# A change to a kernel

A Trainium2 kernel in raw Bass. Each change is traced through the code before it is run; then its result is given, and at the end why.

## The inputs

From the reference program:

~~~python
D_MODEL = 1024
BATCH = 1
SEQ = 256
DEPTH = 1
D_MIX = D_MODEL
ATT_HEADS = 8
ATT_HEAD_DIM = 64
ATT_WIDTH = ATT_HEADS * ATT_HEAD_DIM
DILATED_PATTERNS = ((128, 1), (512, 4), (2048, 16))
Q_BLOCK = 128
ROPE_THETA = 10000.0
GLA_HEADS = 4
GLA_KEY_DIM = 64
GLA_VAL_DIM = 128
GLA_KEY_WIDTH = GLA_HEADS * GLA_KEY_DIM
GLA_VAL_WIDTH = GLA_HEADS * GLA_VAL_DIM
GLA_GATE_RANK = 16
GLA_GATE_NORMALIZER = 16.0
GLA_CHUNK = 64
IN_SPLITS = (ATT_WIDTH, ATT_WIDTH, ATT_WIDTH, GLA_KEY_WIDTH, GLA_KEY_WIDTH,
             GLA_VAL_WIDTH, GLA_VAL_WIDTH, GLA_GATE_RANK)
D_IN = sum(IN_SPLITS)
N_EXPERTS = 32
TOP_K = 4
D_FF = D_MODEL
SWIGLU_LIMIT = 7.0
SWIGLU_ALPHA = 1.702
MOE_BLOCK = 128
NORM_EPS = 1e-6
N_MOD = 6
MLA_HEADS = 8
MLA_Q_RANK = 384
MLA_KV_RANK = 256
MLA_NOPE = 64
MLA_ROPE = 32
MLA_V = 64
ROPE_BASE = 10000.0
DIFF_HEADS = 4
DIFF_D = 64
IN_WIDTH = sum(IN_SPLITS_2)
IN_OFFSETS = tuple(int(v) for v in np.cumsum(IN_SPLITS_2)[:-1])
REL_BUCKETS = 32
IDX_DIM = 64
def setup_inputs(seed=0):
    out = dict(first_inputs(seed))
    for name, value in second_inputs(seed + 1).items():
        if name != "x":
            out[name + "_2"] = value
    for name, value in third_inputs(seed + 2).items():
        if name != "x":
            out[name + "_3"] = value
    return out
def setup_inputs(seed=0):
    import zlib
    import numpy as np
    out = dict(_drawn_inputs(seed))
    spreads = {}
    factors = {'router_b': 2.776,
     'b_gate_up': 4.908,
     'b_down': 5.831,
     'g_post_ffn': 2.838,
     'q_norm_g_2': 8.0,
     'kv_norm_g_2': 8.0,
     'lam_q1_2': 3.386,
     'lam_k1_2': 3.084,
     'lam_q2_2': 8.0,
     'lam_k2_2': 8.0,
     'diff_norm_g_2': 5.011,
     'b_gate_2': 6.204,
     'ffn1_norm_3': 4.508,
     'mix_norm_3': 4.056,
     'b_gate_3': 6.575,
     'q_norm_dsa_3': 8.0,
     'k_norm_dsa_3': 8.0,
     'q_norm_moba_3': 8.0,
     'k_norm_moba_3': 8.0,
     'ffn2_norm_3': 7.807,
     'rel_bias_3': 4.147}
    for name, (base, spread) in spreads.items():
        noise = np.random.default_rng([zlib.crc32(name.encode()), seed]).standard_normal(out[name].shape)
        drawn = base * np.exp(spread * noise) if base else spread * noise
        out[name] = __import__('jax').numpy.asarray(drawn.astype(out[name].dtype))
    for name, factor in factors.items():
        out[name] = (out[name] * factor).astype(out[name].dtype)
    return out
~~~

## The kernel

This version passes the check below. Parts that the changes do not touch are left out, as marked.

~~~python
import math
from contextlib import ExitStack
import numpy as np
import concourse.bass as bass
from concourse import mybir
P = 128
D = 1024
S = 256
TT = S // P
KD = D // P
NEG = -1.0e30
TAKEN = -3.0e38
N_EXP, TOP_K, F_MOE = 32, 4, 1024
CAP = P
F_FFN = 2816
# ... lines 16 to 21 stand in the diff
MLA_QK = MLA_NOPE + MLA_ROPE
DSA_TOPK = 64
ALPHA = 2.0 ** 0.25
LAM_INIT = 0.8 - 0.6 * math.exp(-0.3 * 0)
RAW = 4
MOE_SLOTS = 6
PARTS = 4
VECS = 3
LOW_AHEAD = 1
TILE = 1024
FFN_TILES = 6
FFN_STEPS = F_FFN // GLU
FFN_PAIRS = (FFN_STEPS - 1) // 2
MOE_TILES = 24
NO_ROW = 2 ** 20
GEMM_BANKS = 4
MOD_TILES = 32
MOD_BANK = [2, 3, 2, 6, 7, 6, 7, 6]
MOD_SLOTS = 4
DIL_FILL = [4, 4, 2, 2, 2, 2, 2, 2, 2, 1, 1]
LOOKAHEAD = 2
ALU = mybir.AluOpType
ACT = mybir.ActivationFunctionType
AX = mybir.AxisListType.X
F32 = mybir.dt.float32
F32R = mybir.dt.float32r
I32 = mybir.dt.int32
U32 = mybir.dt.uint32
def shape_constants():
# ... lines 51 to 61 left out
    before = t[:, None] < t[None, :]
# ... lines 63 to 71 left out
    parts = {
        "ident": np.eye(P), "lnc": lnc, "causal": causal, "upto": upto, "same": same, "chunk": chunk,
        "before": before, "ones": np.ones((P, P)), "ramp": np.tile(np.arange(P), (P, 1)),
        "ramp32": np.tile(np.arange(N_EXP), (P, 1)), "cos1": cos1, "sin1": sin1, "cos2": cos2, "sin2": sin2,
        "half": np.full((P, 1), -0.5), "sevens": np.tile([7.0, 7.0 * 1.702], (P, 1)), "pick": pick,
# ... lines 77 to 96 left out
        self.n, self.kts, self.cols, self.loads, self.landed = n, kts, cols, loads, landed
class Block:
    def __init__(self, col, cols, tiles):
        self.col, self.cols, self.tiles = col, cols, tiles
def build(nc, I, out):
    ctx = ExitStack()
    with ctx:
        sb = lambda name, shape, dt=F32: ctx.enter_context(nc.sbuf_tensor(name, shape, dt))
# ... lines 105 to 110 left out
        w_hi = sb("w_hi", [P, PARTS, TILE], F32R)
        w_lo = sb("w_lo", [P, PARTS, TILE], F32R)
        arena = sb("arena", [P, 10888])
        X = sb("X", [P, TT, D])
        HTh = sb("HTh", [P, KD, S], F32R)
        HTl = sb("HTl", [P, KD, S], F32R)
# ... lines 117 to 119 left out
        H = sb("H", [P, TT, D])
        QT = sb("QT", [P, KD, S])
        KT = sb("KT", [P, KD, S])
        MIX = sb("MIX", [P, TT, D])
# ... lines 124 to 136 left out
        NM = sb("NM", [P, 4, 2])
        LS = sb("LS", [P, 4, 2])
        RL = sb("RL", [P, 2])
        MISC = sb("MISC", [P, 64])
# ... lines 141 to 146 stand in the diff
        SELB = sb("SELB", [P, P], F32R)
        bank = [ctx.enter_context(nc.psum_tensor(f"bank{i}", [P, 512], F32)) for i in range(8)]
        def tab(name):
            a, n = TABLE_AT[name]
            return TAB[:, a:a + n]
        ident = tab("ident")
# ... lines 153 to 158 left out
        def arena_at(a, *shape):
            n = int(np.prod(shape))
            v = arena[:, a:a + n]
            if len(shape) == 2:
                return v.rearrange("p (a b) -> p a b", a=shape[0])
            if len(shape) == 3:
                return v.rearrange("p (a b c) -> p a b c", a=shape[0], b=shape[1])
            return v
        tiles = []
# ... lines 168 to 173 left out
        def product(w, inner, cols, block=512):
            kts = inner // P
            blocks = []
            for c in range(0, cols, block):
                n = min(block, cols - c)
                most = min(kts, TILE // n)
                mine = []
                for k in range(0, kts, most):
                    m = min(most, kts - k)
                    src = w[k * P:(k + m) * P, c:c + n].rearrange("(k p) n -> p k n", p=P)
                    mine.append(tile(m, n, [(0, n, src)]))
                blocks.append(Block(c, n, mine))
            return blocks
# ... lines 187 to 196 left out
        G = {}
        vecs = []
        vec_at = {}
        order = []
        def plan_product(name, blocks):
            G[name] = blocks
            for b in blocks:
                order.extend(("tile", t) for t in b.tiles)
# ... lines 205 to 208 left out
        def plan_mods(first, last):
            order.extend(("mod", t) for t in range(first, last))
        order.extend(("first", j) for j in range(2))
        order.append(("tables", None))
        order.extend(("first", j) for j in range(2, 4))
        plan_vec("b_mod1", I["b_mod"][0:1, D:2 * D])
# ... lines 215 to 229 stand in the diff
        order.extend(out1_late)
        plan_product("router", product(I["router_w"][0], D, N_EXP))
        order.append(("moe_bias", None))
# ... lines 233 to 275 left out
        lo_done = sem("lo_done")
        tile_used = sem("tile_used")
        first_half = sem("first_half_of_tokens")
        unit_done = sem("unit_done")
        unit_read = sem("unit_read")
# ... lines 281 to 284 left out
        mod_read = sem("mod_read")
# ... lines 286 to 289 left out
        rows_read = sem("rows_read")
# ... lines 291 to 300 left out
        E = sem
        MOD = [MIX[:, 0, :], MIX[:, 1, :]] + [arena_at(D * i, D) for i in range(4)]
        PROJ1 = arena_at(4 * D, TT, IN1)
# ... lines 304 to 312 left out
        def small(name, n, src=None):
            if name not in small_at:
                a = sum(m for _, m, _ in small_at.values())
                small_at[name] = (a, n, src)
            a, n, _ = small_at[name]
            return SMALL[:, a:a + n]
# ... lines 319 to 342 left out
        def into(buf, base, dv, heads, step=2):
# ... lines 344 to 366 left out
        KL = H[:, :, 512:768]
        GT = KT[:, 2:6, :]
        ATTM = PR[:, 0:2, :]
        STATE = PT[:, :, :].rearrange("p a b -> p (a b)").rearrange("p (n m e) -> p n m e", n=4, m=2)
# ... lines 371 to 377 stand in the diff
        BROWS = arena_at(MO, 2 * F_MOE)
        GL = arena_at(MO + 2048, F_MOE)
        SG = arena_at(MO + 3072, F_MOE)
        AV = arena_at(MO + 4096, F_MOE)
# ... lines 382 to 390 left out
        RT = QT[:, 4, 0:64].rearrange("p (t e) -> p t e", t=2)
        TOPF2 = QT[:, 4, 96:112].rearrange("p (t j) -> p t j", t=TT)
        TOPV2 = QT[:, 4, 112:128].rearrange("p (t j) -> p t j", t=TT)
        TOPI2 = QT[:, 4, 128:144].rearrange("p (t j) -> p t j", t=TT).bitcast(U32)
        PAIR_AT, PAIR_OVER = QT[:, 4, 144:152], QT[:, 4, 152:160]
        PAIR_V = QT[:, 4, 160:176].rearrange("p (s i) -> p s i", s=2)
# ... lines 397 to 402 stand in the diff
        ROW_OUT, ROW_IN = (QT[:, 7, 96 * i:96 * i + N_COLS].bitcast(U32) for i in range(2))
        NOW_IN, NOW_OUT = (QT[:, 7, 200 + i:201 + i].bitcast(U32) for i in range(2))
        BDOWN = KT[0:32, 0:4, :].rearrange("p a b -> p (a b)")
# ... lines 406 to 418 left out
        m_landed = [sem(f"moe_landed{i}") for i in range(MOE_SLOTS)]
        m_hi = sem("moe_hi")
        m_lo = sem("moe_lo")
        m_used = sem("moe_tile_used")
        m_glu_read = sem("moe_glu_read")
        m_lin_read = sem("moe_lin_read")
# ... lines 425 to 428 left out
        m_gather = sem("moe_gather")
        m_xhi = sem("moe_x_hi")
        m_xlo = sem("moe_x_lo")
        m_sig = sem("moe_sigmoid")
        m_act = sem("moe_act")
        m_tr = sem("moe_act_turned")
        m_ahi = sem("moe_act_hi")
        m_alo = sem("moe_act_lo")
# ... lines 437 to 441 left out
        def moe_raw(t):
            return moe_slot(t // 2)[:, TILE * (t % 2):TILE * (t % 2 + 1)]
        def moe_used(it, t):
# ... lines 445 to 452 stand in the diff
        pows_before = []
        group_of = []
        @block.tensor
        def _(pe):
            unit = [0]
            group = [0]
            outs = [0]
            rows = [0]
# ... lines 461 to 465 left out
            def parts(n, j, cols):
                c = slice(j * cols, (j + 1) * cols)
                return w_hi[:, n % PARTS, c], w_lo[:, n % PARTS, c]
            def gemm(name, tts=TT, kt0=0, rows_of=None, tail=False):
                for b in G[name]:
                    kt_all = sum(t.kts for t in b.tiles)
                    lead = rows_of is not None and b is G[name][0]
                    if lead or tail and b is G[name][-1]:
                        at = {}
                        for tt in range(TT):
                            u = unit[0] + tt
                            if u >= GEMM_BANKS:
                                pe.wait_ge(unit_read, u - GEMM_BANKS + 1)
# ... lines 479 to 516 left out
            def turn(tiles):
                for i in range(0, len(tiles), 4):
                    g = group[0]
                    if g >= 2:
                        pe.wait_ge(turned_read, g - 1)
                    for j, src in enumerate(tiles[i:i + 4]):
                        w = src.shape[1]
                        mm = pe.transpose(bank[4 + g % 2][0:w, P * j:P * (j + 1)], src, ident)
                    mm.then_inc(turned, 1)
                    group[0] += 1
            def turned_all():
                pe.wait_ge(turned_read, group[0])
# ... lines 529 to 542 left out
            def turn_half(buf, ready, tt):
                if ready is not None:
                    pe.wait_ge(E(ready), tt + 1)
                turn_split([buf[:, tt, P * k:P * (k + 1)] for k in range(KD)], False)
                return rows[0] - 2
            def next_unit():
                u = unit[0]
                if u >= GEMM_BANKS:
                    pe.wait_ge(unit_read, u - GEMM_BANKS + 1)
                unit[0] += 1
                return bank[u % GEMM_BANKS]
# ... lines 554 to 556 left out
            def mods(n):
                for m in range(mod[0], mod[0] + n):
                    b, k, t = m // KD, m % KD, m // 2
                    earlier = [i for i in range(b) if MOD_BANK[i] == MOD_BANK[b]]
                    if k == 0 and earlier:
                        pe.wait_ge(mod_read, earlier[-1] + 1)
                    if m % 2 == 0:
                        pe.wait_ge(mod_landed[t % MOD_SLOTS], 16 * (t // MOD_SLOTS + 1))
                    mm = pe.matmul(bank[MOD_BANK[b]][:, :], spread_c(k), mod_slot(t)[:, k % 2, :], start=(k == 0), stop=(k == KD - 1))
                    if m % 2 == 1:
                        mm.then_inc(mod_used, 1)
                mod[0] += n
# ... lines 569 to 618 left out
            for n in range(4):
                b = next_unit()
                for k in range(KD):
                    if k % 4 == 0:
                        pe.wait_ge(E(f"mod_first{2 * n + k // 4}"), 16)
                    mm = pe.matmul(b[:, :], spread_c(k), FIRST[2 * n + k // 4][:, k % 4, :], start=(k == 0), stop=(k == KD - 1))
                mm.then_inc(unit_done, 1)
# ... lines 626 to 645 stand in the diff
                pe.matmul(b[:, 0:256], tab("upto"), LA[:, tt, :], start=True, stop=True)
                pe.matmul(b[:, 256:512], tab("same"), LA[:, tt, :], start=True, stop=True).then_inc(unit_done, 1)
            b = next_unit()
# ... lines 649 to 652 left out
            mm.then_inc(unit_done, 1)
# ... lines 654 to 657 left out
            for tt in range(TT):
                for par in range(2):
# ... lines 660 to 664 left out
                    mm.then_inc(unit_done, 1)
            for some in ((0, 2), (1,)):
                b = next_unit()
                for c in some:
                    tt, r = c // 2, HD * (c % 2)
                    for h in range(4):
                        o = HD * (h % 2)
                        mm = pe.matmul(b[o:o + HD, 256 * tt + P * (h // 2):256 * tt + P * (h // 2 + 1)],
# ... lines 673 to 679 stand in the diff
                for h in range(4):
                    mm = pe.matmul(b[:, P * h:P * (h + 1)], ATTM[:, tt, P * h:P * (h + 1)],
                                   PROJ1[:, tt, 2048 + P * h:2048 + P * (h + 1)], start=True, stop=True)
                mm.then_inc(unit_done, 1)
                for par in range(2):
# ... lines 685 to 689 left out
                            mm = pe.matmul(b[HD * c:HD * (c + 1), P * m:P * (m + 1)], GT[r:r + HD, m, n * HD:(n + 1) * HD],
                                           STATE[r:r + HD, n, m, :], start=True, stop=True)
                    mm.then_inc(unit_done, 1)
# ... lines 693 to 701 stand in the diff
            pe.matmul(b[:, 32:64], tab("ones"), MASKS[:, 0, :], start=True, stop=False)
# ... lines 703 to 709 stand in the diff
                pe.wait_ge(E("pair_rows"), i // TOP_K + 1)
                mm = pe.matmul(b[:, 0:2 * N_EXP], PAIR_ROW[:, i, :], PAIR_COL[:, i, :, :].rearrange("p s e -> p (s e)"),
                               start=(i == 0), stop=(i == pairs - 1))
            mm.then_inc(unit_done, 1)
            pe.wait_ge(unit_read, unit[0])
# ... lines 715 to 718 left out
            def turn_rows_in(half):
# ... lines 720 to 722 left out
                mm.then_inc(m_gather, 1)
            pe.wait_ge(E("zeroed"), 1)
            zero_bank(bank[0], True, True)
            zero_bank(bank[1], True, True).then_inc(E("moe_begun"), 1)
# ... lines 727 to 733 stand in the diff
            pe.wait_ge(m_xlo, 1)
            turn_rows_in(1)
            pe.wait_ge(E("moe_bias_rest"), 1)
            pe.wait_ge(E("moe_bias_low"), 1)
            pe.wait_ge(E("n_pass"), 1)
            n_pass = pe.value_load(NPASS[0:1, 0:1], min_val=1, max_val=2)
            with pe.Fori(0, n_pass) as ps:
                with pe.Fori(0, N_EXP) as ex:
                    it = ps * N_EXP + ex
                    def up_block(b):
                        acc = bank[2 + b]
                        if b % 2 == 0:
                            pe.wait_ge(m_glu_read, it * 2 + b // 2 + 1)
                        else:
                            pe.wait_ge(m_lin_read, it * 2 + b // 2 + 1)
                        pe.matmul(acc[:, :], SELB[:, :], BHL[:, 512 * b:512 * (b + 1)], start=True, stop=False)
                        for i in range(4):
                            t = 4 * b + i
                            if b == 0 and i == 2:
                                pe.wait_ge(m_xlo, it * 2 + 2)
                            pe.wait_ge(m_lo, it * MOE_TILES + t + 1)
# ... lines 755 to 757 left out
                            mm.then_inc(m_used, 1)
                    def down_tiles(first, last):
                        for t in range(first, last):
                            half, n, i = (t - 16) // 4, (t - 16) // 2 % 2, t % 2
# ... lines 762 to 801 left out
            def ffn(name, src, ready):
# ... lines 803 to 842 left out
                def down_half(n, i, tt, last):
                    c = slice(tt * P, (tt + 1) * P)
                    for k in range(2):
                        wh, wl = parts(n + i, k, 512)
# ... lines 847 to 929 left out
        def _(dve):
            steps = [0]
            units = [0]
# ... lines 933 to 939 left out
            def step(ins):
                steps[0] += 1
                ins.then_inc(chain, 1)
                dve.wait_ge(chain, steps[0])
            def mark(ins, name):
                ins.then_inc(E(name), 1)
                dve.wait_ge(E(name), 1)
            def signal(name):
                dve.sem_inc(E(name), 1)
            def unit():
                alone[0] += 1
                dve.wait_ge(unit_done, alone[0])
                units[0] += 1
                return bank[(units[0] - 1) % GEMM_BANKS]
# ... lines 954 to 958 left out
            def split_to(n):
                for i in range(split[0], n):
                    low(i, i + 1)
                split[0] = max(split[0], n)
# ... lines 963 to 968 left out
            def gemm(name, put, tts=TT, then={}, tail=None):
                def read(b):
                    for tt in range(tts):
                        if tail is not None and b is G[name][-1] and tt == 0:
                            wait_half()
                        else:
                            dve.wait_ge(tile_used, b.tiles[-1].n + 1)
                        units[0] += 1
                        put(bank[(units[0] - 1) % GEMM_BANKS][:, 0:b.cols], tt, b)
                        if tail is not None and b is G[name][-1]:
                            tail(tt, b.tiles[-1].n + 1)
                    then.get(G[name].index(b), lambda: None)()
                last = None
                for b in G[name]:
                    split_to(b.tiles[-1].n + 1)
                    if last is not None:
                        read(last)
                    last = b
                read(last)
                if tail is None:
                    ahead(last.tiles[-1].n + 1)
# ... lines 990 to 1006 left out
            def release(ins):
                ins.then_inc(unit_read, 1)
                dve.wait_ge(unit_read, units[0])
# ... lines 1010 to 1150 left out
            def ffn(name, put, alpha=False, tail=lambda tt, nxt: None):
                f = FFN[name]
                n0, last = f.n0, FFN_STEPS - 1
# ... lines 1154 to 1276 left out
            def rotate1(tt):
# ... lines 1278 to 1280 left out
                t += [H[:, 1, 512 * i:512 * (i + 1)].rearrange("p (h e) -> p h e", e=32) for i in range(2)]
                cos = tab("cos1")[:, 32 * tt:32 * (tt + 1)].unsqueeze(1).to_broadcast([P, 16, 32])
                sin = tab("sin1")[:, 32 * tt:32 * (tt + 1)].unsqueeze(1).to_broadcast([P, 16, 32])
# ... lines 1284 to 1289 stand in the diff
                if i in (3, 6):
                    mod_block()
# ... lines 1292 to 1296 left out
            dve.wait_ge(E("small"), 16 * len(small_at))
# ... lines 1298 to 1318 left out
            for tt in range(TT):
                for par in range(2):
                    dst = ATTM[:, tt, :].rearrange("p (m two c) -> p two m c", m=2, two=2)[:, par]
# ... lines 1322 to 1333 left out
            for tt in range(TT):
                release(dve.tensor_copy(OG[:, tt, :], unit()[:, :]))
                for par in range(2):
                    dst = OG[:, tt, :].rearrange("p (m two e) -> p two m e", m=2, two=2)[:, par]
# ... lines 1338 to 1353 left out
            def first_norms(tt, nxt):
# ... lines 1355 to 1366 left out
                else:
                    modulated(0)
                    onto(k)
                    rows_half(0)
                    modulated(1)
# ... lines 1372 to 1378 stand in the diff
            for tt in range(TT):
                ins = dve.max_index(TOPI2[:, tt, :], TOPV2[:, tt, :], RT[:, tt, :])
            step(ins)
            step(dve.tensor_copy(TOPF2, TOPI2))
            for tt in range(TT):
                ins = dve.tensor_tensor(PAIR_E[:, tt], tab("ramp32").unsqueeze(1).to_broadcast([P, TOP_K, N_EXP]),
# ... lines 1385 to 1392 left out
            for tt in range(TT):
                ins = dve.tensor_tensor(PAIR_TMP[:, tt], PAIR_E[:, tt],
                                        b[:, N_EXP * tt:N_EXP * (tt + 1)].unsqueeze(1).to_broadcast([P, TOP_K, N_EXP]), ALU.mult)
            step(ins)
# ... lines 1397 to 1402 stand in the diff
            step(dve.scalar_tensor_tensor(PAIR_AT, PAIR_OVER, -float(CAP), PAIR_AT, ALU.mult, ALU.add))
            step(dve.tensor_tensor(PAIR_V[:, 0], tab("pair"), PAIR_V[:, 1], ALU.subtract))
            pair_e = PAIR_E.rearrange("p t j e -> p (t j) e")
            for i in range(2):
                ins = dve.tensor_tensor(PAIR_COL[:, :, i, :], pair_e,
                                        PAIR_V[:, i].unsqueeze(2).to_broadcast([P, TT * TOP_K, N_EXP]), ALU.mult)
            step(ins)
            for tt in range(TT):
                i = slice(TOP_K * tt, TOP_K * (tt + 1))
                dve.tensor_tensor(PAIR_ROW[:, i, :], tab("ramp").unsqueeze(1).to_broadcast([P, TOP_K, CAP]),
                                  PAIR_AT[:, i].unsqueeze(2).to_broadcast([P, TOP_K, CAP]), ALU.is_equal).then_inc(E("pair_rows"), 1)
# ... lines 1414 to 1422 left out
            for tt in range(TT):
                ins = dve.tensor_tensor(PAIR_TMP[:, tt], PAIR_E[:, tt], GATE_P[:, tt].unsqueeze(2).to_broadcast([P, TOP_K, N_EXP]),
# ... lines 1425 to 1431 left out
            n_pass = dve.value_load(NPASS[0:1, 0:1], min_val=1, max_val=2)
            pows_before.append(len(pow_widths))
            dve.sem_inc(m_alo, 2)
            dve.sem_inc(m_lin_read, 2)
            def low_of(b, half, lo, hi, done, hi_made, lo_made):
                k = slice(4 * half, 4 * half + 4)
# ... lines 1438 to 1476 stand in the diff
                for k in range(2):
                    o, g = moe_slot(2 + 2 * tt + pair)[:, D * k:D * (k + 1)], GATE_P[:, tt, 2 * pair + k:2 * pair + k + 1]
                    if pair == k == 0:
                        dve.wait_ge(E("moe_over"), tt + 1)
                        for i in range(2):
                            c = slice(512 * i, 512 * (i + 1))
                            ins = dve.scalar_tensor_tensor(Y[:, tt, c], o[:, c], g, bank[2 - 2 * tt + i][:, :], ALU.mult, ALU.add)
# ... lines 1484 to 1592 left out
            def put3(s, tt, b):
# ... lines 1594 to 1599 left out
                for c, e, bias, first in pieces:
                    dst, src = PROJ3[:, tt, c:e], s[:, c - b.col:e - b.col]
# ... lines 1602 to 1667 left out
        def _(act):
# ... lines 1669 to 1671 left out
            rows = [0]
# ... lines 1673 to 1678 left out
            def split_to(n):
                for i in range(split[0], n):
                    high(i, tiles[i].landed, i - PARTS + 1 if i >= PARTS else None)
                split[0] = max(split[0], n)
            def gemm(*names, hold=0):
                n = G[names[-1]][-1].tiles[-1].n + 1
                split_to(min(n + PARTS - hold, moe_at if n <= moe_at else len(tiles)))
# ... lines 1686 to 1701 left out
            def turned_to(dsts):
                for dst, rows, n in dsts:
                    g = group[0]
                    act.wait_ge(turned, g + 1)
                    src = bank[4 + g % 2][0:rows, 0:n]
                    if len(dst.shape) == 3:
                        src = src.rearrange("p (a b) -> p a b", a=dst.shape[1])
                    act.activation(dst, src, ACT.Copy).then_inc(turned_read, 1)
                    group[0] += 1
# ... lines 1711 to 1741 left out
            def ffn(name):
                f = FFN[name]
                n0, last = f.n0, FFN_STEPS - 1
                before = FFN_NAMES.index(name) * FFN_STEPS
                def silu(used):
                    act.wait_ge(tile_used, used)
                    for tt in range(TT):
                        act.activation(FA[:, tt, :], bank[6 + tt][:, 0:GLU], ACT.Silu).then_inc(E("ffn_silu"), 1)
                def turned_high(turn):
                    act.wait_ge(E("ffn_turned"), turn + before)
                    act.activation(AFTh[:, :, :], bank[5][:, :].rearrange("p (a b) -> p a b", a=2),
                                   ACT.Copy).then_inc(E("ffn_turned_hi"), 1)
# ... lines 1754 to 1772 left out
            act.wait_ge(E("c_in"), 16)
            for i in range(2):
# ... lines 1775 to 1784 stand in the diff
            act.wait_ge(E("z_exp"), 1)
            act.activation(az, az, ACT.Ln, bias=1.0).then_inc(E("z_log"), 1)
# ... lines 1787 to 1790 left out
            act.activation(SR, PROJ1[:, :, 2560:3072], ACT.Silu).then_inc(E("silu_r"), 1)
# ... lines 1792 to 1796 left out
            act.activation(BHL[0:2 * N_EXP, :], BROWS[0:2 * N_EXP, :], ACT.Copy).then_inc(E("moe_bias_high"), 1)
# ... lines 1798 to 1807 left out
            act.wait_ge(E("n_pass"), 1)
            n_pass = act.value_load(NPASS[0:1, 0:1], min_val=1, max_val=2)
            def high_of(b, half, hi, done, made, hi_made):
                act.wait_ge(made, done)
                act.activation(hi[:, 4 * half:4 * half + 4, :], bank[b][:, :].rearrange("p (a b) -> p a b", a=4),
                               ACT.Copy).then_inc(hi_made, 1)
            def out_half(n, used, stored, read=m_down_read):
                act.wait_ge(m_used, used)
                act.wait_ge(m_out, stored)
# ... lines 1817 to 1862 stand in the diff
            squares(Y)
            ffn("f1")
# ... lines 1865 to 1870 left out
            act.activation(MISC[:, 18:20], MISC[:, 16:18], ACT.Exp).then_inc(E("lam_exp"), 1)
# ... lines 1872 to 1911 left out
        def _(pool):
# ... lines 1913 to 1919 left out
                    pool.tensor_tensor(st_out[:, k % 2, 0:n], st_in[:, k % 2, 0:n], tab("half").to_broadcast([P, n]),
                                       ALU.pow).then_inc(pow_out, 1)
# ... lines 1922 to 1953 left out
            n_pass = pool.value_load(NPASS[0:1, 0:1], min_val=1, max_val=2)
# ... lines 1955 to 1972 left out
        def _(sp):
# ... lines 1974 to 1982 left out
            def load(n, loads, freed):
# ... lines 1984 to 1986 left out
                dst = raw[:, n % RAW, 0:t.kts * t.cols].rearrange("p (k n) -> p k n", k=t.kts)
                for part, src in loads(dst):
                    sp.dma_start(part, src).then_inc(raw_landed[n % RAW], 16)
            def load_ffn(f, first):
# ... lines 1991 to 1997 left out
                n0, last = f.n0, FFN_STEPS - 1
# ... lines 1999 to 2010 left out
            for kind, c in order:
                if kind == "first":
                    sp.dma_start(FIRST[c], mod_src(1 - c // 4, 512 * (c // 2 % 2), 4 * (c % 2), 4)).then_inc(E(f"mod_first{c}"), 16)
                elif kind == "tables":
# ... lines 2015 to 2021 stand in the diff
                elif kind == "moe_bias":
                    sp.wait_ge(E("mix1"), TT)
                    for copy in range(2):
                        sp.dma_start(BROWS[N_EXP * copy:N_EXP * (copy + 1), :], I["moe_b"]).then_inc(E("moe_bias_landed"), 16)
                    sp.dma_start(BDOWN, I["b_down"][0]).then_inc(E("b_down"), 16)
                elif kind == "tile":
                    load(c.n, lambda dst: [(dst[:, :, a:a + m], src) for a, m, src in c.loads],
                         c.n - RAW + 1 if c.n >= RAW else None)
                    if c.n == RAW - 1:
                        sp.dma_start(TMASK, I["gla_mask"]).then_inc(E("gla_mask"), 16)
                        sp.dma_start(WGLR[:, :], I["w_gate_lr"][0]).then_inc(E("gate_lr"), 16)
                    if c.n == G["out1"][0].tiles[0].n + RAW - 1:
# ... lines 2034 to 2036 left out
                        sp.dma_start(skew_dram.ap().rearrange("h (p n) -> h p n", p=P),
                                     arr_dram.ap().unsqueeze(1).to_broadcast([24, P, 384])).then_inc(E("rel_skewed"), 16)
                elif kind == "vec":
# ... lines 2040 to 2042 left out
                    sp.dma_start(VEC[:, c % VECS, :], src[0:1, :].to_broadcast([P, D])).then_inc(vec_landed[c % VECS], 16)
                elif kind == "mem":
                    sp.wait_ge(E("diff_done"), 1)
                    sp.dma_start(H[:, :, :], I["mem_2"][0].rearrange("(t p) n -> p t n", p=P)).then_inc(E("mem_in"), 16)
# ... lines 2047 to 2049 left out
                elif kind == "moe":
# ... lines 2051 to 2057 left out
                    n_pass = sp.value_load(NPASS[0:1, 0:1], min_val=1, max_val=2)
# ... lines 2059 to 2099 left out
    arrays.update(table=TABLE, buckets=BUCKETS, gla_mask=GLA_MASK, moe_w=moe_w, moe_b=moe_b)
    I = {name: nc.dram_tensor(f"in_{name}", a.shape, mybir.dt.from_np(a.dtype), kind="ExternalInput").ap()
         for name, a in arrays.items()}
# ... lines 2103 to 2106 left out
~~~

## The check

Each version is built for the chip and then run in the instruction-level simulator with its race detector on. The run must end, and the outputs must be finite and agree with the reference within bounds. A version can fail by a data race, a semaphore race, a deadlock, NaN or inf, wrong values, a read of memory that it has not written, or a refusal by the build. The simulator fills memory that was never written with NaN and refuses most reads of bytes that still belong to an earlier tile.

## Change 1, to the kernel above

~~~diff
--- before.py
+++ after.py
@@ -16,6 +16,7 @@
 GLU = 256
 HD = 64
 IN1 = 3088
+GATE_LR = 16
 IN2 = 2208
 IN3 = 5444
 MLA_H, MLA_NOPE, MLA_ROPE = 8, 64, 32
@@ -141,6 +142,7 @@
         TOPV = sb("TOPV", [P, 8])
         TOPI = sb("TOPI", [P, 8], U32)
         NPASS = sb("NPASS", [P, 1], I32)
+        NLAST = sb("NLAST", [P, 1], I32)
         TOPF = sb("TOPF", [P, 8])
         WGLR = sb("WGLR", [16, 256])
         ZERO = sb("ZERO", [P, P], F32R)
@@ -215,15 +217,20 @@
         plan_vec("g_pre_mix", I["g_pre_mix"])
         order.extend(("first", j) for j in range(4, 8))
         plan_vec("b_mod0", I["b_mod"][0:1, 0:D])
-        plan_product("in1", product(I["w_in"][0], D, IN1))
+        plan_product("in1", product(I["w_in"][0][:, 0:IN1 - GATE_LR], D, IN1 - GATE_LR))
+        early = order[-len(G["in1"]) * 4 + 8:]
+        del order[-len(early):]
+        plan_mods(0, 4)
         plan_vec("b_mod2", I["b_mod"][0:1, 2 * D:3 * D])
         plan_vec("g_post_mix", I["g_post_mix"])
         plan_vec("b_mod3", I["b_mod"][0:1, 3 * D:4 * D])
+        order.extend(early)
+        plan_product("gate_lr", product(I["w_in"][0][:, IN1 - GATE_LR:IN1], D, GATE_LR))
         plan_product("out1", product(I["w_out"][0], D, D))
         out1_at = len(order) - len(G["out1"][0].tiles) * 2 + RAW
         out1_late = order[out1_at:]
         del order[out1_at:]
-        plan_mods(0, 16)
+        plan_mods(4, 16)
         plan_vec("b_mod4", I["b_mod"][0:1, 4 * D:5 * D])
         plan_vec("g_pre_ffn", I["g_pre_ffn"])
         plan_mods(16, 24)
@@ -371,7 +378,7 @@
         OG = Y[:, :, 0:512]
         SR = Y[:, :, 512:1024]
         AN = MISC[:, 0:8].rearrange("p (m n) -> p m n", m=2)
-        GLRT = QT[0:16, 6, :]
+        GLRT = KT[0:16, 5, :]
         MO = 4 * D
         XETh, XETl = HTh[:, :, 0:CAP], HTl[:, :, 0:CAP]
         AVTh, AVTl = HTh[:, :, CAP:2 * CAP], HTl[:, :, CAP:2 * CAP]
@@ -397,6 +404,7 @@
         GATE_P = QT[:, 4, 176:184].rearrange("p (t j) -> p t j", t=TT)
         TOP_NEG, TOP_SUM, TOP_INV = (QT[:, 4, 184 + 2 * i:186 + 2 * i] for i in range(3))
         GATET = QT[0:32, 5, :]
+        LOGITT = QT[0:32, 6, :]
         SEVENS = tab("sevens")
         N_COLS = 2 * N_EXP + 3
         ROW_F, ROW_E = QT[:, 6, 0:N_COLS], QT[:, 6, 128:192]
@@ -445,8 +453,9 @@
             return it * MOE_TILES + MOE_TILES + t + 1
         def mod_slot(t):
             if t < MOD_TILES - 8:
-                return (MIX[:, :, 512:1024], PROJ1[:, 0, 0:1024].rearrange("p (k n) -> p k n", k=2),
-                        PROJ1[:, 1, 0:1024].rearrange("p (k n) -> p k n", k=2), arena_at(3 * D, 2, 512))[t % MOD_SLOTS]
+                proj = [PROJ1[:, tt, 0:1024].rearrange("p (k n) -> p k n", k=2) for tt in range(TT)]
+                return (MIX[:, :, 512:1024], arena_at(3 * D, 2, 512), arena_at(2 * D, 2, 512) if t < 16 else proj[0],
+                        arena_at(D, 2, 512) if t < 12 else proj[1])[t % MOD_SLOTS]
             return arena_at(MO + 2048 + 1024 * (t % MOD_SLOTS), 2, 512)
         block = ctx.enter_context(nc.Block())
         pow_widths = []
@@ -626,20 +635,29 @@
             pe.wait_ge(E("setup"), 16 * 4)
             b = next_unit()
             pe.matmul(b[0:24, 0:384], SMALLB[:, 0:24], BUCK[:, 0:384], start=True, stop=True).then_inc(unit_done, 1)
+            def turned_gemm(name):
+                t = G[name][0].tiles[0]
+                b = next_unit()[0:t.cols, 0:S]
+                pe.wait_ge(lo_done, t.n + 1)
+                for k in range(KD):
+                    wh, wl = parts(t.n, k, t.cols)
+                    pe.matmul(b, wh, HTh[:, k, :], start=(k == 0), stop=False)
+                    pe.matmul(b, wh, HTl[:, k, :], start=False, stop=False)
+                    mm = pe.matmul(b, wl, HTh[:, k, :], start=False, stop=(k == KD - 1))
+                mm.then_inc(tile_used, 1)
             gemm("in1", rows_of=(H, "h1"))
+            turned_gemm("gate_lr")
             pe.wait_ge(E("rope1"), 1)
             turn_rows(Y)
             attend(A_DIL, DIL_FILL)
             pe.wait_ge(E("dil_out"), 1)
-            mods(2)
-            turn([PROJ1[:, tt, 3072:3088] for tt in range(TT)])
-            turned_all()
             pe.wait_ge(E("gate_lr"), 16)
+            pe.wait_ge(E("gate_lr_in"), 1)
             b = next_unit()
             for tt in range(TT):
                 mm = pe.matmul(b[:, 256 * tt:256 * (tt + 1)], GLRT[:, tt * P:(tt + 1) * P], WGLR[:, :], start=True, stop=True)
             mm.then_inc(unit_done, 1)
-            mods(6)
+            mods(7)
             pe.wait_ge(E("log_a"), 1)
             for tt in range(TT):
                 b = next_unit()
@@ -673,7 +691,7 @@
                                        KL[r:r + HD, tt, HD * h:HD * (h + 1)],
                                        PROJ1[r:r + HD, tt, 2048 + P * h:2048 + P * (h + 1)], start=True, stop=True)
                 mm.then_inc(unit_done, 1)
-            mods(3)
+            mods(4)
             pe.wait_ge(E("gla_state"), 1)
             for tt in range(TT):
                 b = next_unit()
@@ -693,9 +711,18 @@
             mods(8)
             gemm("out1", rows_of=(MIX, "mix1"), tail=True)
             mods(8)
-            gemm("router", rows_of=(H, "h2"))
+            turn_half(H, "h2", 0)
+            mods(5)
+            turn_half(H, "h2", 1)
+            mods(3)
+            pe.wait_ge(rows_read, rows[0])
+            turned_gemm("router")
             pe.sem_inc(m_used, MOE_TILES)
-            mods(2)
+            b = next_unit()
+            pe.wait_ge(E("logits"), 1)
+            for tt in range(TT):
+                mm = pe.transpose(b[:, N_EXP * tt:N_EXP * (tt + 1)], LOGITT[:, tt * P:(tt + 1) * P], ident[0:N_EXP, 0:N_EXP])
+            mm.then_inc(unit_done, 1)
             pe.wait_ge(E("routed"), 1)
             b = next_unit()
             pe.matmul(b[:, 0:32], tab("before"), MASKS[:, 0, :], start=True, stop=True)
@@ -703,7 +730,6 @@
             pe.matmul(b[:, 32:64], tab("before"), MASKS[:, 1, :], start=False, stop=True)
             pe.matmul(b[:, 64:96], tab("ones"), MASKS[:, 0, :], start=True, stop=False)
             pe.matmul(b[:, 64:96], tab("ones"), MASKS[:, 1, :], start=False, stop=True).then_inc(unit_done, 1)
-            mods(3)
             b = next_unit()
             pairs = TT * TOP_K
             for i in range(pairs):
@@ -727,7 +753,6 @@
             pe.wait_ge(E("gates"), 1)
             turn([GATES[:, tt, :] for tt in range(TT)])
             turned_all()
-            mods(3)
             pe.wait_ge(mod_read, len(MOD_BANK))
             pe.wait_ge(m_rows, 16)
             turn_rows_in(0)
@@ -1284,6 +1309,14 @@
                 rotate(x[:, 0], x[:, 1], o[:, 0], o[:, 1], cos, sin, t)
             copy_out("in1", lambda tt, c, n: PROJ1[:, tt, c:c + n], then={2: lambda: rotate1(0), 3: lambda: rotate1(1)})
             signal("rope1")
+            def take_turned(name, dst):
+                t = G[name][0].tiles[0]
+                split_to(t.n + 1)
+                dve.wait_ge(tile_used, t.n + 1)
+                units[0] += 1
+                release(dve.tensor_copy(dst, bank[(units[0] - 1) % GEMM_BANKS][0:t.cols, 0:S]))
+            take_turned("gate_lr", GLRT)
+            signal("gate_lr_in")
             def in_dil(i):
                 if i < 3:
                     split_to(first_tile("out1") + 2 + i)
@@ -1372,7 +1405,10 @@
                     rows_half(1)
             gemm("out1", mixed, tail=first_norms)
             mod_block()
-            gemm("router", lambda s, tt, b: release(dve.tensor_tensor(RT[:, tt, :], s, small("router_b", 32), ALU.add)))
+            take_turned("router", LOGITT)
+            signal("logits")
+            release(dve.tensor_tensor(RT, unit()[:, 0:TT * N_EXP].rearrange("p (t e) -> p t e", t=TT),
+                                      small("router_b", 32).unsqueeze(1).to_broadcast([P, TT, N_EXP]), ALU.add))
             for tt in range(TT):
                 ins = dve.max(TOPV2[:, tt, :], RT[:, tt, :])
             step(ins)
@@ -1397,6 +1433,8 @@
             step(dve.tensor_reduce(MISC[:, 23:24], b[:, 64:96], AX, ALU.max))
             dve.sem_inc(unit_read, 1)
             mark(dve.tensor_scalar(NPASS[:, :], MISC[:, 23:24], float(CAP), 1.0, ALU.is_gt, ALU.add), "n_pass")
+            step(dve.tensor_scalar(MISC[:, 60:61], MISC[:, 23:24], float(CAP), float(N_EXP), ALU.is_gt, ALU.mult))
+            mark(dve.tensor_scalar(NLAST[:, :], MISC[:, 60:61], float(N_EXP - 1), None, ALU.add), "n_last")
             step(dve.tensor_reduce(PAIR_AT, PAIR_TMP.rearrange("p t j e -> p (t j) e"), AX, ALU.add))
             step(dve.tensor_scalar(PAIR_OVER, PAIR_AT, float(CAP), None, ALU.is_ge))
             dve.tensor_tensor(PAIR_V[:, 1], tab("pair"), PAIR_OVER, ALU.mult)
@@ -1438,39 +1476,43 @@
                 dve.wait_ge(hi_made, done)
                 dve.tensor_tensor(lo[:, k, :], bank[b][:, :].rearrange("p (a b) -> p a b", a=4),
                                   hi[:, k, :].bitcast(F32), ALU.subtract).then_inc(lo_made, 1)
+            last = dve.value_load(NLAST[0:1, 0:1], min_val=N_EXP - 1, max_val=2 * N_EXP - 1)
+            def lows(it, first, last):
+                for t in range(first, last):
+                    dve.wait_ge(m_hi, it * MOE_TILES + t + 1)
+                    dve.tensor_tensor(w_lo[:, t % PARTS, :], moe_raw(t), w_hi[:, t % PARTS, :].bitcast(F32),
+                                      ALU.subtract).then_inc(m_lo, 1)
+            def take_linear(it, half):
+                f = slice(512 * half, 512 * (half + 1))
+                dve.wait_ge(m_used, moe_used(it, 8 * half + 7))
+                dve.tensor_scalar(AV[:, f], bank[3 + 2 * half][:, :], 7.0, -7.0, ALU.min, ALU.max).then_inc(m_lin_read, 1)
+            def activate(it, half):
+                f = slice(512 * half, 512 * (half + 1))
+                dve.wait_ge(m_lin_read, it * 2 + 3 + half)
+                dve.wait_ge(m_sig, it * 2 + half + 1)
+                dve.scalar_tensor_tensor(AV[:, f], AV[:, f], 1.0, SG[:, f], ALU.add, ALU.mult).then_inc(m_act, 1)
+            def expert(it):
+                lows(it, 4, 10)
+                take_linear(it, 0)
+                activate(it, 0)
+                lows(it, 10, 15)
+                low_of(6, 0, AVTl, AVTh, it * 2 + 1, m_ahi, m_alo)
+                lows(it, 15, 19)
+                take_linear(it, 1)
+                activate(it, 1)
+                low_of(7, 0, XETl, XETh, it * 2 + 3, m_xhi, m_xlo)
+                lows(it, 19, 21)
+                low_of(6, 1, AVTl, AVTh, it * 2 + 2, m_ahi, m_alo)
+                lows(it, 21, 22)
+                low_of(7, 1, XETl, XETh, it * 2 + 4, m_xhi, m_xlo)
+                lows(it, 22, MOE_TILES)
+            lows(0, 0, 4)
             low_of(7, 0, XETl, XETh, 1, m_xhi, m_xlo)
             low_of(7, 1, XETl, XETh, 2, m_xhi, m_xlo)
-            with dve.Fori(0, n_pass) as ps:
-                with dve.Fori(0, N_EXP) as ex:
-                    it = ps * N_EXP + ex
-                    def lows(first, last):
-                        for t in range(first, last):
-                            dve.wait_ge(m_hi, it * MOE_TILES + t + 1)
-                            dve.tensor_tensor(w_lo[:, t % PARTS, :], moe_raw(t), w_hi[:, t % PARTS, :].bitcast(F32),
-                                              ALU.subtract).then_inc(m_lo, 1)
-                    def take_linear(half):
-                        f = slice(512 * half, 512 * (half + 1))
-                        dve.wait_ge(m_used, moe_used(it, 8 * half + 7))
-                        dve.tensor_scalar(AV[:, f], bank[3 + 2 * half][:, :], 7.0, -7.0, ALU.min, ALU.max).then_inc(m_lin_read, 1)
-                    def activate(half):
-                        f = slice(512 * half, 512 * (half + 1))
-                        dve.wait_ge(m_lin_read, it * 2 + 3 + half)
-                        dve.wait_ge(m_sig, it * 2 + half + 1)
-                        dve.scalar_tensor_tensor(AV[:, f], AV[:, f], 1.0, SG[:, f], ALU.add, ALU.mult).then_inc(m_act, 1)
-                    lows(0, 10)
-                    take_linear(0)
-                    activate(0)
-                    lows(10, 15)
-                    low_of(6, 0, AVTl, AVTh, it * 2 + 1, m_ahi, m_alo)
-                    lows(15, 19)
-                    take_linear(1)
-                    activate(1)
-                    low_of(7, 0, XETl, XETh, it * 2 + 3, m_xhi, m_xlo)
-                    lows(19, 21)
-                    low_of(6, 1, AVTl, AVTh, it * 2 + 2, m_ahi, m_alo)
-                    lows(21, 22)
-                    low_of(7, 1, XETl, XETh, it * 2 + 4, m_xhi, m_xlo)
-                    lows(22, MOE_TILES)
+            with dve.Fori(0, last) as it:
+                expert(it)
+                lows(it + 1, 0, 4)
+            expert(last)
             split_to(FFN["f1"].n0 + 4)
             def add_pairs(tt, pair):
                 dve.wait_ge(E(f"pairs_in{tt}{pair}"), 16)
@@ -1775,10 +1817,9 @@
                 act.activation(CS[i], CCOL[:, 4 * i:4 * i + 4].unsqueeze(2).to_broadcast([P, 4, P]), ACT.Silu).then_inc(E("c_act"), 1)
             split_to(PARTS)
             lead(first_tile("in1"))
-            gemm("in1")
+            gemm("in1", "gate_lr")
             rows_to(QT)
             attend(A_DIL)
-            turned_to([(GLRT, 16, 256)])
             az = H[:, :, 0:256]
             act.wait_ge(E("z_abs"), 1)
             act.activation(az, az, ACT.Exp, scale=-1.0).then_inc(E("z_exp"), 1)
@@ -1817,46 +1858,52 @@
                 act.activation(OUTE[:, 512 * n:512 * (n + 1)], bank[n][:, :], ACT.Copy, scale=1.0 / 1.702).then_inc(read, 1)
             act.sem_inc(m_glu_read, 2)
             act.wait_ge(E("moe_begun"), 1)
+            act.activation(MISC[:, 22:23], TOP_SUM[:, 0:1], ACT.Silu)
+            act.wait_ge(E("n_last"), 1)
+            last = act.value_load(NLAST[0:1, 0:1], min_val=N_EXP - 1, max_val=2 * N_EXP - 1)
+            def highs(it, first, last):
+                for t in range(first, last):
+                    act.wait_ge(m_landed[t // 2 % MOE_SLOTS], it * (16 * MOE_TILES // (2 * MOE_SLOTS)) + 16 * (t // (2 * MOE_SLOTS) + 1))
+                    act.wait_ge(m_used, moe_used(it, t - PARTS))
+                    act.activation(w_hi[:, t % PARTS, :], moe_raw(t), ACT.Copy).then_inc(m_hi, 1)
+            def take_glu(it, half):
+                f = slice(512 * half, 512 * (half + 1))
+                act.wait_ge(m_used, moe_used(it, 8 * half + 3))
+                act.activation(GL[:, f], bank[2 + 2 * half][:, :], ACT.Relu, bias=SEVENS[:, 0:1], scale=-1.0).then_inc(m_glu_read, 1)
+            def gated(it, half):
+                f = slice(512 * half, 512 * (half + 1))
+                act.wait_ge(m_glu_read, it * 2 + 3 + half)
+                act.activation(SG[:, f], GL[:, f], ACT.Silu, bias=SEVENS[:, 1:2], scale=-1.702).then_inc(m_sig, 1)
+            def begin(it):
+                highs(it, 0, 2)
+                out_half(0, moe_used(it, -3), it * 16 + 16)
+                highs(it, 2, 4)
+                out_half(1, moe_used(it, -1), it * 16 + 16)
+            def expert(it):
+                highs(it, 4, 9)
+                take_glu(it, 0)
+                highs(it, 9, 10)
+                gated(it, 0)
+                highs(it, 10, 15)
+                high_of(6, 0, AVTh, it * 2 + 1, m_tr, m_ahi)
+                highs(it, 15, 17)
+                take_glu(it, 1)
+                highs(it, 17, 18)
+                gated(it, 1)
+                highs(it, 18, 20)
+                high_of(7, 0, XETh, it * 2 + 3, m_gather, m_xhi)
+                highs(it, 20, 22)
+                high_of(6, 1, AVTh, it * 2 + 2, m_tr, m_ahi)
+                highs(it, 22, 23)
+                high_of(7, 1, XETh, it * 2 + 4, m_gather, m_xhi)
+                highs(it, 23, MOE_TILES)
+            begin(0)
             high_of(7, 0, XETh, 1, m_gather, m_xhi)
             high_of(7, 1, XETh, 2, m_gather, m_xhi)
-            act.activation(MISC[:, 22:23], TOP_SUM[:, 0:1], ACT.Silu)
-            with act.Fori(0, n_pass) as ps:
-                with act.Fori(0, N_EXP) as ex:
-                    it = ps * N_EXP + ex
-                    def highs(first, last):
-                        for t in range(first, last):
-                            act.wait_ge(m_landed[t // 2 % MOE_SLOTS], it * (16 * MOE_TILES // (2 * MOE_SLOTS)) + 16 * (t // (2 * MOE_SLOTS) + 1))
-                            act.wait_ge(m_used, moe_used(it, t - PARTS))
-                            act.activation(w_hi[:, t % PARTS, :], moe_raw(t), ACT.Copy).then_inc(m_hi, 1)
-                    def take_glu(half):
-                        f = slice(512 * half, 512 * (half + 1))
-                        act.wait_ge(m_used, moe_used(it, 8 * half + 3))
-                        act.activation(GL[:, f], bank[2 + 2 * half][:, :], ACT.Relu, bias=SEVENS[:, 0:1], scale=-1.0).then_inc(m_glu_read, 1)
-                    def gated(half):
-                        f = slice(512 * half, 512 * (half + 1))
-                        act.wait_ge(m_glu_read, it * 2 + 3 + half)
-                        act.activation(SG[:, f], GL[:, f], ACT.Silu, bias=SEVENS[:, 1:2], scale=-1.702).then_inc(m_sig, 1)
-                    highs(0, 2)
-                    out_half(0, moe_used(it, -3), it * 16 + 16)
-                    highs(2, 4)
-                    out_half(1, moe_used(it, -1), it * 16 + 16)
-                    highs(4, 9)
-                    take_glu(0)
-                    highs(9, 10)
-                    gated(0)
-                    highs(10, 15)
-                    high_of(6, 0, AVTh, it * 2 + 1, m_tr, m_ahi)
-                    highs(15, 17)
-                    take_glu(1)
-                    highs(17, 18)
-                    gated(1)
-                    highs(18, 20)
-                    high_of(7, 0, XETh, it * 2 + 3, m_gather, m_xhi)
-                    highs(20, 22)
-                    high_of(6, 1, AVTh, it * 2 + 2, m_tr, m_ahi)
-                    highs(22, 23)
-                    high_of(7, 1, XETh, it * 2 + 4, m_gather, m_xhi)
-                    highs(23, MOE_TILES)
+            with act.Fori(0, last) as it:
+                expert(it)
+                begin(it + 1)
+            expert(last)
             for n in range(2):
                 out_half(n, n_pass * (N_EXP * MOE_TILES) + MOE_TILES - 2 + 2 * n, n_pass * (16 * N_EXP) + 16, E("last_out"))
             split_to(FFN["f1"].n0 + 4)
@@ -2015,7 +2062,7 @@
                     load_tables()
                 elif kind == "mod":
                     if c < MOD_SLOTS:
-                        sp.wait_ge(E("rope1"), 1)
+                        sp.wait_ge(E("h1"), TT)
                     else:
                         sp.wait_ge(mod_used, c - MOD_SLOTS + 1)
                     sp.dma_start(mod_slot(c), mod_src(2 + c // 8, 512 * (c // 4 % 2), 2 * (c % 4), 2)).then_inc(mod_landed[c % MOD_SLOTS], 16)
~~~

### Trace

1. Hunks in order.
- `GATE_LR = 16`, and a new tile `NLAST` of [P, 1] I32.
- Plan: in1 shrinks to 3072 columns. Mod tiles 0..3 and three vecs go before its last 16 tiles, and a product `gate_lr` follows.
- `GLRT` moves from QT row 6 to KT row 5. `LOGITT` is new at QT[0:32, 6].
- `mod_slot` now uses MIX, then arena 3D, 2D and D, then PROJ1.
- PE: `turned_gemm` is added, the `turn` of PROJ1[3072:3088] goes, the `mods` counts are redistributed, and router logits are made turned and transposed back.
- DVE: `take_turned`, the RT add over both halves, `NLAST`, and the expert loop flattened with the last expert peeled.
- ACT: the same peel, with `begin(0)` ahead of the two `high_of` calls.
- SP: the first four mods wait `E("h1")` instead of `E("rope1")`.

2. Plan arithmetic. in1 has 3072/512 = 6 blocks, `most` = 2, so 4 tiles each and 24 in all. `order[-len(G["in1"]) * 4 + 8:]` is `order[-16:]`, all tiles, leaving tiles 0..7 in front. gate_lr is one tile (8 k-tiles x 16 columns = 128 wide), number 24. The old in1 had 24 + 1 tiles, so out1 still begins at 25. Tile numbers still rise in load order.

3. Does SP block itself at the early mods? It waits h1 >= 2. Before it stand vecs b_mod1, g_pre_mix and b_mod0, the FIRST pieces and in1 tiles 0..7. Tile 4 waits for the release of tile 0, and up to tile 7 only tiles 0..3 must be freed. PE reaches in1 once h1 is made, so consumption of the first tiles can proceed while SP holds no later tile. Producing h1 needs only the loads in front. The vec reloads b_mod2, g_post_mix and b_mod3 take slots 0, 1 and 2, previously held by b_mod1, g_pre_mix and b_mod0, vectors planned ahead of in1. No cycle is visible.

4. Mod slots. Each block is 4 tiles; tile c loads for modulation `2 + c // 8`. Taking MOD[i] as modulation i's home, MOD[3] = arena D is written from block 2 on, MOD[4] = 2D from block 4, MOD[5] = 3D from block 6.
- Slot 3 uses arena D for tiles 3, 7 and 11. Tile 11 is block 2's last, consumed before that block can be evacuated.
- Slot 2 uses 2D up to tile 14, in block 3, ahead of block 4.
- Slot 1 uses 3D up to tile 21, in block 5, ahead of block 6.
- The first PROJ1 slot is tile 15, which waits `mod_used` >= 12; that needs PE past m = 23, after its `rope1` wait if the attention carries those steps.

Tile 0 overwrites MIX halves holding MOD[0] and MOD[1]; h1 >= 2 follows both normalised halves. Other early tenants of arena D..4D are in omitted lines.

5. `mods` totals. Printed old counts are 2+6+3+8+8+2+3+3 = 35; new are 7+4+8+8+5+3 = 35. Unprinted calls therefore still make up 64. Up to the state matmuls both give 11, and both give 8 before out1. Between `log_a` and the state, PE is one m behind. If DIL_FILL (sum 24) counts m, block 3 ends at m = 31, one past `mods(7)`. Would a DVE `mod_block` for block 3 before `log_a` deadlock? That DVE stretch and the intermediate PE calls are left out; nothing printed places it there.

6. `turned_gemm("gate_lr")`. Output is bank[0:16, 0:256], stationary [128, 16], moving [128, 256]; 1 KiB of a bank, 24 matmuls with one start and one stop. The Trainium skill describes `first_mm` then accumulation, which this follows. HTh and HTl still hold h1, since the next rows go to QT. It waits `lo_done` >= 25; DVE reaches `split_to(25)` without awaiting PE beyond in1. It raises `tile_used` to 25, which `take_turned` awaits. PE takes one unit without `unit_done`, and DVE advances `units` without `alone`, so counts agree.

7. GLRT bytes. `take_turned` writes 16 partitions x 256. `release` waits its own `unit_read`, then `signal("gate_lr_in")`, and PE waits that. Are QT rows in use then? `rows_to(QT)` fills them with turned Y, which explains the move. GT = KT[:, 2:6] overlaps KT row 5, but GT belongs to the stage after the log gates, which GLRT's matmul feeds. Whether attention touches KT is not printed. PE's removed `turn` is matched by ACT's removed `turned_to`, so `group` stays equal on both sides.

8. Router. `turn_half` for tt 0, `mods(5)`, half 1, `mods(3)`, then `rows_read` for all rows. Block 7 first waits `mod_read` >= 6 (earlier block 5, bank 6). Blocks 4 and 5 are the modulation 4 planned beside g_pre_ffn, needed to make h2, so DVE has read them. Tiles 28..31 wait `mod_used` 25..28, met by m up to 55, done earlier. DVE's later wait for block 7 can only come sooner.

9. Logits. LOGITT [32, 256] is released and `logits` signalled; PE transposes [32, 128] against ident[0:32, 0:32] into [128, 32] twice, all fp32 and within one bank. `unit_done` is raised on the last transpose, and DVE's `unit()` waits for it. The RT shape [P, 2, 32] matches the bias broadcast, and `release` completes RT before `dve.max`. Two units before, two now. LOGITT shares QT row 6 with ROW_F, a column set for the pair rows after routing; LOGITT's readers are finished by then.

10. NLAST. `is_gt` times 32, plus 31, gives 31 or 63. MISC[:, 60:61] is written under `step` and read next. `mark` waits completion, and ACT waits `n_last` before its load. `Fori(0, last)` plus `expert(last)` runs 32 or 64 experts, equal to n_pass x 32.

11. Peeled order at expert 0. ACT `highs(0, 0, 2)` needs `m_used` >= 21 and 22; PE's `sem_inc` of 24 supplies them. `out_half(0, 22, 16)` and `out_half(1, 24, 16)` follow, on banks zeroed before `moe_begun`. Then `high_of`. DVE runs `lows(0, 0, 4)` needing `m_hi` 1..4, all given by `begin(0)`, then `low_of`. PE stands at `m_xlo` >= 1. A cycle would need `m_out` or the first weight landings to depend on `m_xlo`; those increments are omitted, and no printed line makes that link. At expert 1, `begin(1)` uses `moe_used(1, -3)` = 46, m_out 32; `lows(1, 0, 4)` needs `m_hi` 25..28. The last trip makes `begin(last)` before `expert(last)`, so nothing is loaded past the end.

12. Weighing. No printed line fails. The riskiest new accesses are the early mod loads into arena D..4D, ordered by `sp.wait_ge(E("h1"), TT)`, and the `m_out` wait moved ahead of the first `high_of`. Their remaining counterparts are omitted, as is block 3's reader. The slot limits 12, 16 and 24 fit the MOD writes. A pass is forecast, with an unseen early reader in the arena or a deadlock as the main ways to fail.

Verdict before the run: it passes the check (chance of passing: 70 in 100).

### Result

The version failed with a data race.

~~~text
PsumBankConflict: PSUM bank conflict (core 0): PE WRITE(bank2) and the earlier DVE READ(bank2) both use PSUM bank 2, partitions 0-31, and nothing orders them: the earlier instruction is DVE instruction #119 and engine PE is only synchronized with DVE instructions through #118.
Prior Instruction I-5955 : DVE TensorTensor wait:S[vec_landed2]>=32 out=[dt.float32@arena_set+1024:[[10888, 128], [1, 512]]] in=[dt.float32@bank2_set:[[512, 128], [1, 512]], dt.float32@VEC_set+2048:[[3072, 128], [1, 512]]] op=AluOpType.add  update:S[mod_read]++1
Current Instruction I-638 :  PE Matmult wait:S[unit_read]>=15 out=[dt.float32@bank2_set:[[512, 128], [1, 256]]] in=[dt.float32@WGLR_set:[[256, 16], [1, 256]], dt.float32@KT_set+1280:[[2048, 16], [1, 128]]] start_tensor_calc=True stop_tensor_calc=True tile_size=(32, 128) tile_position=(0, 0) 
~~~

## Trying a fix

The message sets the matmul of `GLRT` and `WGLR` into bank 2 against DVE #119, which adds a bias to bank 2 and writes arena + 1024, the first half of `MOD[3]`. That is modulation block 2, and `MOD_BANK[2]` is 2. PE's wait, `unit_read` >= 15, means unit 18. Before it stand 4 first units, 1 for `BUCK`, 12 for in1 and 1 for `turned_gemm("gate_lr")`. The old in1 had 7 blocks, 14 units, so this product was unit 19 in bank 3. Shrinking in1 and adding one turned unit moved it to bank 2, and `unit_read` does not count modulation reads. PE must await block 2's `mod_read`, 3, before this unit. A wait there orders both users and covers bank 3's block 1 too; later modulation blocks use banks 6 and 7.

~~~diff
--- before.py
+++ after.py
@@ -654,4 +654,5 @@
             pe.wait_ge(E("gate_lr"), 16)
             pe.wait_ge(E("gate_lr_in"), 1)
+            pe.wait_ge(mod_read, 3)
             b = next_unit()
             for tt in range(TT):
~~~

DVE raises `mod_read` once per block, so 3 includes #119. The message has #119 run before this matmul, so the wait cannot depend on it and adds no cycle; later increments come from the same engine and are ordered after the counted ones. Units after this one stay shifted by one bank, and block 3 now ends at m = 31, one past `mods(7)`. Either could show a second conflict or a deadlock in left-out lines. Chance of passing: 72 in 100.

The patched version passed the check.

The run confirms that ordering block 2's read before the gate matmul removes the conflict and that no deadlock or second conflict follows in the simulator; the patched version was not run on a chip. The wait cures the fault, and the change stays whole.

## Why change 1 failed

The rule is the message's, and the Trainium skill's PSUM page agrees: a PE write and a DVE read of one bank and quadrant together raise `PSUM_COLLISION`. Before the change the gate matmul took the bank of block 1, not that of block 2. The `start=True` write can also destroy the unread block. A chip could end with that error and wrong values (not run).

The trace in hindsight. Step 6 stopped short. Its balance is true, but it counted units only for semaphore balance ("so counts agree") and never took the unit number modulo `GEMM_BANKS`. Step 7 then treated the gate matmul's GLRT bytes and not its output bank. Step 5 recounted `mods` but never set `MOD_BANK` beside the unit banks.

Printed lines pointed to it, though the body of `attend` and some DVE lines before the gate matmul are left out; that `attend` takes no units is confirmed only by the message. `DIL_FILL` sums to 24, the end of block 2. Before the gate matmul `mod_block()` is printed for `i in (3, 6)` only, so two reads, not three, are shown there, and PE's printed waits just before that matmul name `dil_out`, `gate_lr`, `gate_lr_in` and, in `next_unit`, `unit_read`, but not `mod_read`.

Step 12's "No printed line fails" is therefore wrong, and its ranked risks, the arena loads and `m_out`, are not what failed.

To carry over. When a change alters how many units a rotating bank counter hands out, recompute the bank of every later unit. Compare it with blocks parked in the same banks under another semaphore, here `mod_read`, and where two engines meet in one bank and quadrant, find the wait that orders them.
